# A change to a kernel

A Trainium2 kernel in Tile. Each change is traced through the code before it is run; then its result is given, and at the end why.

## The inputs

From the reference program:

~~~python
D_MODEL = 2048
BATCH = 1
SEQ = 1024
DEPTH = 1
D_MIX = D_MODEL
D_A = D_MIX // 2
CHUNK = 128
A_GROUPS = 8
A_GROUP_W = D_A // A_GROUPS
D_B = D_MIX - D_A
HEAD_DIM = 64
N_Q_HEADS = D_B // HEAD_DIM
N_KV_HEADS = 4
Q_PER_KV = N_Q_HEADS // N_KV_HEADS
D_KV = N_KV_HEADS * HEAD_DIM
WINDOW = 128
BLOCK = WINDOW
ROPE_THETA = 10000.0
NORM_EPS = 1e-5
SPLIT_SIZES = (D_A, D_A, D_A, D_B, D_KV, D_KV, D_B)
D_IN = sum(SPLIT_SIZES)
kernel_name = "hymba_gmlp_swa_sink_adaln"
_first_inputs = setup_inputs
_narrow_inputs = setup_inputs
~~~

The reference program's inputs, by name, type and shape:

~~~text
x: float32 [1, 1024, 2048]
c: float32 [1, 2048]
w_ada: float32 [1, 2048, 6144]
b_ada: float32 [1, 6144]
norm_g: float32 [1, 2048]
w_in: float32 [1, 2048, 5632]
ln_v_g: float32 [1, 1024]
ln_v_b: float32 [1, 1024]
w_spatial: float32 [1, 8, 128, 128]
b_spatial: float32 [1, 8, 128]
sinks: float32 [1, 16]
w_out: float32 [1, 2048, 2048]
w_ada_final: float32 [2048, 4096]
b_ada_final: float32 [4096]
final_norm_g: float32 [2048]
~~~

## The kernel

This version passes the check below.

~~~python
from collections import deque
from contextlib import ExitStack, nullcontext
import numpy as np
import concourse.bass as bass
import concourse.tile as tile
from concourse import mybir
from concourse._compat import with_exitstack
F32 = mybir.dt.float32
F32R = mybir.dt.float32r
AF = mybir.ActivationFunctionType
ALU = mybir.AluOpType
P = 128
D = 2048
S = 1024
HALF = 512
KT = D // P
EPS = 1e-5
NEG = -1e30
NF = 14
NR = 40
GROUPS = ["u0", "u1", "kv", "q0", "q1", "va0", "va1", "zb0", "zb1", "za0", "za1"]
GI = {g: i for i, g in enumerate(GROUPS)}
ADA = {"scale": 0, "shift": 1, "gate": 2, "scale_f": 3, "shift_f": 4}
C_G, C_B, C_FG, C_LG, C_LB, NCOL = 0, 16, 96, 112, 120, 128
def R(t):
    return t.bitcast(F32R)
@with_exitstack
def hybrid_layer(ctx: ExitStack, tc: tile.TileContext, A, out):
    nc = tc.nc
    sp, act, dve, pool, pe = nc.sync, nc.scalar, nc.vector, nc.gpsimd, nc.tensor
    sb = ctx.enter_context(tc.tile_pool(name="sb", bufs=1))
    psum = ctx.enter_context(tc.tile_pool(name="psum", bufs=1, space=bass.MemoryType.PSUM))
    dram = ctx.enter_context(tc.tile_pool(name="dram", bufs=1, space=bass.MemoryType.DRAM))
    def st(shape, name):
        return sb.tile(shape, F32, tag=name, name=name)
    smalls, turn = {}, {}
    def sm(w, tag, bufs=4, p=P):
        i = turn.get(tag, 0)
        turn[tag] = i + 1
        key = (tag, i % bufs)
        if key not in smalls:
            smalls[key] = st([p, w], f"{tag}_s{i}")
        return smalls[key]
    banks8 = {t: [psum.tile([P, 512], F32, tag=f"{t}{i}", name=f"{t}{i}") for i in range(4)] for t in ("mm", "att")}
    def four(tag):
        return banks8[tag]
    sc_bank, pt_bank, pv_bank = banks8["att"][:2], banks8["att"][2], banks8["att"][3]
    cols = st([P, NCOL], "cols")
    cb = st([P, D], "cb")
    ident = st([P, P], "ident")
    mask = st([P, 256], "mask")
    ones = st([P, P], "ones")
    tril = st([P, P], "tril")
    snk = st([P, 16], "snk")
    nsnk = st([P, 16], "nsnk")
    mhalf = st([P, 4], "mhalf")
    scale_c = st([P, KT], "scale_c")
    shift_c = st([P, KT], "shift_c")
    gate_c = st([P, KT], "gate_c")
    scf_c = st([P, KT], "scf_c")
    shf_c = st([P, KT], "shf_c")
    corr = st([P, 16], "corr")
    corr2 = st([P, 8], "corr2")
    rx = [st([P, 4], f"rx{h}") for h in range(2)]
    ssx = st([P, 8], "ssx")
    w_raw = [st([P, 2, 512], f"wr{i}") for i in range(3)]
    w_hi = [st([P, 512], f"wh{i}") for i in range(3)]
    w_lo = [st([P, 512], f"wl{i}") for i in range(3)]
    ring = [st([P, 1024], f"ring{i}") for i in range(3)]
    K1 = [st([P, 640], f"k1_{j}") for j in range(4)]
    K2 = [st([P, 640], f"k2_{j}") for j in range(4)]
    V = [st([P, 4, P], f"v{j}") for j in range(5)]
    Y = [st([P, 2, 512], f"y{j}") for j in range(8)]
    F = [st([P, 512], f"t{i}") for i in range(NF)]
    free = deque(F)
    free_r = deque(st([P, 512], f"r{i}") for i in range(NR))
    cs, pring, tt, zz, misc = F[0:2], F[2:5], F[5:9], F[9:13], F[13]
    def al():
        return free.popleft()
    def fr(*ts):
        free.extend(ts)
    def alr():
        return free_r.popleft()
    def frr(*ts):
        free_r.extend(ts)
    rows_d = dram.tile([5, KT, P], F32, name="rows_d")
    raws = list(w_raw)
    nw = [0, 0]
    lo_pool = [False]
    ahead = [False]
    def boost():
        return tc.high_priority() if ahead[0] else nullcontext()
    def chunk(src):
        r = raws[nw[0] % len(raws)]
        nw[0] += 1
        with boost():
            if nw[0] < 3:
                for i in range(2):
                    sp.dma_start(out=r[:, i, :], in_=src[:, i, :])
            else:
                sp.dma_start(out=r, in_=src)
        return r
    def split_w(r, kk, keep=None, on_pool=False):
        i = nw[1] % 3
        nw[1] += 1
        with boost():
            if keep is not None:
                act.activation(R(keep[:, :256]), r[:, kk, 256:], AF.Copy)
                dve.tensor_tensor(R(keep[:, 256:512]), r[:, kk, 256:], keep[:, :256], op=ALU.subtract)
                act.activation(R(w_hi[i][:, :256]), r[:, kk, :256], AF.Copy)
                dve.tensor_tensor(R(w_lo[i][:, :256]), r[:, kk, :256], w_hi[i][:, :256], op=ALU.subtract)
                return R(w_hi[i]), R(w_lo[i])
            act.activation(R(w_hi[i]), r[:, kk, :], AF.Copy)
            (pool if on_pool else dve).tensor_tensor(R(w_lo[i]), r[:, kk, :], w_hi[i], op=ALU.subtract)
        return R(w_hi[i]), R(w_lo[i])
    nr = [0]
    rings = list(ring)
    def next_ring():
        i = nr[0]
        nr[0] += 1
        return rings[i % len(rings)]
    def mod_col(kind, kt, dst, cuts=(1, 1)):
        acc = C_B + 16 * ADA[kind] + kt
        prev = cols[:, acc:acc + 1]
        for hf in range(2):
            t, n = next_ring(), 1024 // cuts[hf]
            sp.dma_start(out=t, in_=A["ada"][ADA[kind], kt][:, hf * 1024:hf * 1024 + 1024])
            for i in range(cuts[hf]):
                o = dst if hf and i == cuts[1] - 1 else sm(1, "pc")
                w = t[:, n * i:n * i + n]
                c0 = hf * 1024 + n * i
                dve.tensor_tensor_reduce(w, w, cb[:, c0:c0 + n], scale=1.0, scalar=prev,
                                         op0=ALU.mult, op1=ALU.add, accum_out=o)
                prev = o
            yield
    def x_stat(t):
        for hf in range(2):
            r = next_ring()
            sp.dma_start(out=r, in_=A["xn"][4 + t][:, hf * 1024:hf * 1024 + 1024])
            act.activation(r, r, AF.Square, accum_out=ssx[:, 2 * t + hf:2 * t + hf + 1])
            yield
    def rstd_cols(dst, ss, n):
        dve.tensor_scalar(ss, ss, 1.0 / n, EPS, op0=ALU.mult, op1=ALU.add)
        pool.tensor_tensor(dst, ss, mhalf[:, :dst.shape[1]], op=ALU.pow)
    def spread(cols_, b, dst, dg):
        for t in range(4):
            dve.tensor_scalar(dg[:, t * P:t * P + P], ident, cols_[:, t:t + 1], None, op0=ALU.mult)
        for t in range(4):
            pe.matmul(b[:, t * P:t * P + P], lhsT=ones, rhs=dg[:, t * P:t * P + P], start=True, stop=True)
        act.activation(dst, b, AF.Copy)
    def to_row(i, c):
        pe.transpose(pv_bank[:KT, :P], c, ident)
        t = sm(P, "row", bufs=1, p=KT)
        act.activation(t, pv_bank[:KT, :P], AF.Copy)
        sp.dma_start(out=rows_d[i], in_=t)
    def load_row(i, pc, t):
        src = rows_d[i].rearrange("k p -> (k p)")[pc * 512:pc * 512 + 512]
        sp.dma_start(out=t, in_=src.partition_broadcast(P))
        return t
    def mm3(o, lh, ll, rh, rl, first, last):
        pe.matmul(o, lhsT=lh, rhs=rh, start=first, stop=False)
        pe.matmul(o, lhsT=lh, rhs=rl, start=False, stop=False)
        pe.matmul(o, lhsT=ll, rhs=rh, start=False, stop=last)
    Hh, Hl = [None] * KT, [None] * KT
    def feature_major(ps, c, W, kt):
        w = slice(c * P, c * P + P)
        mm3(ps, W[0][:, w], W[1][:, w], R(Hh[kt]), R(Hl[kt]), kt == 0, kt == KT - 1)
    def token_major(ps, t, W, kt, w, opens=True, closes=True):
        tk = slice(t * P, t * P + P)
        mm3(ps, R(Hh[kt])[:, tk], R(Hl[kt])[:, tk], W[0][:, w], W[1][:, w], opens and kt == 0, closes and kt == KT - 1)
    def kt_step(g, banks, W, kt):
        if g == "kv":
            for c in range(2):
                feature_major(banks[c], c, W, kt)
            for t in range(4):
                token_major(banks[2 + t // 2][:, (t % 2) * 256:(t % 2) * 256 + 256], t, W, kt, slice(256, 512),
                            t % 2 == 0, t % 2 == 1)
        elif g in ("va0", "va1"):
            for t in range(4):
                token_major(banks[t], t, W, kt, slice(0, 512))
        else:
            for c in range(4):
                feature_major(banks[c], c, W, kt)
    bg = deque()
    def soon():
        return tc.high_priority(600)
    side = []
    credit = [0.0, 0.0]
    def tick():
        credit[0] += credit[1]
        while credit[0] >= 1 and side:
            credit[0] -= 1
            try:
                next(side[0])
                settle()
            except StopIteration:
                side.pop(0)
    def drain():
        while side:
            credit[0] = 1
            tick()
    def background(n):
        while n > 0 and bg:
            try:
                next(bg[0])
                n -= 1
            except StopIteration:
                bg.popleft()
    def project(gs, tags, per_kt=None, bgn=None, after_kt=None, pool_lo=(), steps=None):
        banks = {g: four(t) for g, t in zip(gs, tags)}
        raw = {}
        for kt, g in steps or [(kt, g) for kt in range(KT) for g in gs]:
            if g == gs[0] and per_kt is not None:
                per_kt(kt)
            if (g, kt // 2) not in raw:
                raw[g, kt // 2] = chunk(A["win"][GI[g], kt // 2])
            W = split_w(raw[g, kt // 2], kt % 2, on_pool=lo_pool[0] or (g in pool_lo and kt > 1))
            kt_step(g, banks[g], W, kt)
            if g == gs[-1]:
                if after_kt is not None:
                    after_kt(kt)
                tick()
                if bgn and kt % 2:
                    background(bgn[kt // 2 % len(bgn)])
        return banks
    def grab(dst, ps):
        with tc.high_priority():
            act.activation(dst, ps, AF.Copy)
    def rope(X1, X2, ta, tb, cos, sin):
        dve.tensor_tensor(ta, X1, cos, op=ALU.mult)
        pool.tensor_tensor(tb, X2, sin, op=ALU.mult)
        dve.tensor_tensor(ta, ta, tb, op=ALU.subtract)
        dve.tensor_tensor(tb, X1, sin, op=ALU.mult)
        pool.tensor_tensor(X2, X2, cos, op=ALU.mult)
        dve.tensor_tensor(X2, X2, tb, op=ALU.add)
        act.activation(R(X1), ta, AF.Copy)
        dve.tensor_tensor(R(ta), ta, X1, op=ALU.subtract)
        act.activation(R(tb), X2, AF.Copy)
        dve.tensor_tensor(R(X2), X2, tb, op=ALU.subtract)
        return X1, tb, ta, X2
    def k_stack(parts, j):
        h1, h2, l1, l2 = parts
        rs = slice(32 * j, 32 * j + 32)
        for k, (a, b) in ((K1[j], (h1, h2)), (K2[j], (l1, l2))):
            for r, s in enumerate((a, b, a, b)):
                sp.dma_start(out=k[32 * r:32 * r + 32, P:], in_=s[rs])
    def q_stack(parts, pair):
        Q = [alr() for _ in range(2)]
        for i in range(2):
            hh = 2 * pair + i
            for r, s in enumerate(parts):
                sp.dma_start(out=Q[i][32 * r:32 * r + 32], in_=s[32 * hh:32 * hh + 32])
        return Q
    def v_stage(ps):
        for t in range(4):
            src = ps[t // 2][:, (t % 2) * 256:(t % 2) * 256 + 256].rearrange("p (k d) -> p k d", k=4)
            v = V[1 + t]
            act.activation(R(v[:, :, 0:64]), src, AF.Copy)
            dve.tensor_tensor(R(v[:, :, 64:128]), src, v[:, :, 0:64], op=ALU.subtract)
    def scores(h, kv, pair, n, Q):
        i0 = turn.get("sc", 0)
        turn["sc"] = i0 + 1
        h0 = 4 * kv + 2 * pair
        sps, p = sc_bank[i0 % 2], pring[i0 % len(pring)]
        lo = P if h == 0 and n == 0 else 0
        mk = mask[:, lo:]
        nm, d2, e2, r2 = sm(2, "nm"), sm(2, "d2"), sm(2, "e2"), sm(2, "r2")
        ps = [p[:, 256 * i + lo:256 * i + 256] for i in range(2)]
        os = [sps[:, 256 * i + lo:256 * i + 256] for i in range(2)]
        ks = slice(n * P + lo, n * P + 256)
        for i in range(2):
            q = R(Q[i])[:, n * P:n * P + P]
            pe.matmul(os[i], lhsT=q, rhs=R(K1[kv])[:, ks], start=True, stop=False)
            pe.matmul(os[i], lhsT=q, rhs=R(K2[kv])[:, ks], start=False, stop=True)
        with soon():
            for i in range(2):
                dve.tensor_tensor_reduce(ps[i], os[i], mk, scale=-0.125, scalar=nsnk[:, h0 + i:h0 + i + 1],
                                         op0=ALU.add, op1=ALU.min, accum_out=nm[:, i:i + 1])
            dve.tensor_tensor(e2, snk[:, h0:h0 + 2], nm, op=ALU.add)
            for i in range(2):
                act.activation(ps[i], ps[i], AF.Exp, bias=nm[:, i:i + 1], scale=-1.0, accum_out=d2[:, i:i + 1])
            act.activation(e2, e2, AF.Exp)
            dve.tensor_tensor(d2, d2, e2, op=ALU.add)
            dve.reciprocal(r2, d2)
            act.activation(ps[0], ps[0], AF.Copy, scale=r2[:, 0:1])
            dve.tensor_tensor(ps[1], ps[1], r2[:, 1:2].broadcast_to((P, 256 - lo)), op=ALU.mult)
        return p, lo // P
    def probs_t(p, j0):
        for j in range(j0, 2):
            for i in range(2):
                c = 256 * j + P * i
                pe.transpose(pt_bank[:, c:c + P], p[:, 256 * i + P * j:256 * i + P * j + P], ident)
        ph, pl = alr(), alr()
        with soon():
            w = slice(256 * j0, 512)
            act.activation(R(ph[:, w]), pt_bank[:, w], AF.Copy)
            dve.tensor_tensor(R(pl[:, w]), pt_bank[:, w], ph[:, w], op=ALU.subtract)
        return ph, pl, j0
    def values(kv, pair, n, ph, pl, j0):
        pv = pv_bank
        for j in range(j0, 2):
            v = R(V[n + j])[:, kv, :]
            pe.matmul(pv[:, :256], lhsT=v, rhs=R(ph)[:, 256 * j:256 * j + 256], start=j == j0, stop=False)
            pe.matmul(pv[:, :256], lhsT=v, rhs=R(pl)[:, 256 * j:256 * j + 256], start=False, stop=j == 1)
        frr(ph, pl)
        y = Y[4 + kv][:, pair, n * P:n * P + P]
        tmp = sm(P, "av", bufs=2)
        with soon():
            act.activation(tmp[:64], pv[64:, :P], AF.Copy)
            act.activation(tmp[64:], pv[:64, P:256], AF.Copy)
            dve.tensor_tensor(y[:64], pv[:64, :P], tmp[:64], op=ALU.add)
            dve.tensor_tensor(y[64:], pv[64:, P:256], tmp[64:], op=ALU.add)
    def x_pair(kv):
        return Y[4 + kv][:, 0, :], Y[4 + kv][:, 1, :]
    def tpair(i):
        return tt[2 * (i % 2)], tt[2 * (i % 2) + 1]
    Qs, parts = {}, {}
    def rope_q(kv):
        parts[kv] = rope(*x_pair(kv), *tpair(kv), *cs)
    def stack(kv, pair):
        Qs[kv, pair] = q_stack(parts[kv], pair)
    done = [0]
    def attention(h):
        units = [(kv, pair, n) for kv in range(4) for pair in range(2) for n in range(4)]
        p, pt = {}, {}
        for s_ in range(len(units) + 3):
            if 0 <= s_ - 2 < len(units):
                pt[s_ - 2] = probs_t(*p.pop(s_ - 2))
            if 0 <= s_ - 3:
                values(*units[s_ - 3], *pt.pop(s_ - 3))
                done[0] = s_ - 2
            if s_ < len(units):
                kv, pair, n = units[s_]
                p[s_] = scores(h, kv, pair, n, Qs[kv, pair])
                if n == 3:
                    frr(*Qs.pop((kv, pair)))
                    if kv < 3:
                        stack(kv + 1, pair)
                if pair == 0 and n == 2 and kv < 3:
                    rope_q(kv + 1)
            yield
    spat_d = dram.tile([2, P, 1024], F32, name="spat_d")
    def prep_spatial(h):
        wsp, rg = ring[:2]
        if h:
            sp.dma_start(out=wsp, in_=spat_d[0])
            sp.dma_start(out=rg, in_=spat_d[1])
            return wsp, rg
        sp.dma_start(out=wsp.rearrange("p (g t) -> p g t", g=8), in_=A["wsT"])
        sp.dma_start(out=rg, in_=A["bs"].rearrange("g t -> (g t)").partition_broadcast(P))
        dve.tensor_tensor(wsp.rearrange("p (g t) -> p g t", g=8), wsp.rearrange("p (g t) -> p g t", g=8),
                          tril.unsqueeze(1).broadcast_to((P, 8, P)), op=ALU.mult)
        for q in range(2):
            b = sc_bank[q]
            for i in range(4):
                pe.matmul(b[:, i * P:i * P + P], lhsT=ones, rhs=wsp[:, (4 * q + i) * P:(4 * q + i + 1) * P], start=True, stop=True)
            for i in range(4):
                g = 4 * q + i
                ri = rg[:, g * P:g * P + P]
                dve.scalar_tensor_tensor(ri, b[:, i * P:i * P + P], cols[:, C_LB + g:C_LB + g + 1], ri, op0=ALU.mult, op1=ALU.add)
        sp.dma_start(out=spat_d[0], in_=wsp)
        sp.dma_start(out=spat_d[1], in_=rg)
        return wsp, rg
    def norm_v(h):
        assert not waiting
        if h == 0:
            for i in range(2):
                load_row(4, i, zz[i])
        for t in range(4):
            va = [Y[t][:, i, :] for i in range(2)]
            if h == 0:
                for i in range(2):
                    dve.scalar_tensor_tensor(va[i], va[i], rx[0][:, t:t + 1], zz[i], op0=ALU.mult, op1=ALU.add)
                yield
            stt, mv, rs = sm(12, "bst"), sm(2, "mv"), sm(1, "rs")
            for i in range(2):
                dve.bn_stats(stt[:, 6 * i:6 * i + 6], va[i])
            dve.bn_aggr(mv, stt.rearrange("p (a b) -> p a b", a=2))
            dve.tensor_scalar(mv[:, 1:2], mv[:, 1:2], EPS, None, op0=ALU.add)
            pool.tensor_tensor(rs, mv[:, 1:2], mhalf[:, :1], op=ALU.pow)
            yield
            for i in range(2):
                dve.tensor_scalar(va[i], va[i], mv[:, 0:1], rs, op0=ALU.subtract, op1=ALU.mult)
            yield
    S_ = cs + pring + tt[:3]
    def spatial(wsp, rg):
        for g in range(8):
            b = banks8["att"][g % 4]
            for t in range(4):
                pe.matmul(b[:, t * P:t * P + P], lhsT=Y[t][:, g // 4, (g % 4) * P:(g % 4) * P + P],
                          rhs=wsp[:, g * P:g * P + P], start=True, stop=True)
            dve.scalar_tensor_tensor(S_[g].rearrange("p (a b) -> p a b", a=4), b.rearrange("p (a b) -> p a b", a=4),
                                     cols[:, C_LG + g:C_LG + g + 1],
                                     rg[:, g * P:g * P + P].unsqueeze(1).broadcast_to((P, 4, P)),
                                     op0=ALU.mult, op1=ALU.add)
            if g % 2:
                yield
    waiting = []
    def z_mul(base):
        for c in range(4):
            y = Y[base + c // 2][:, c % 2, :]
            pool.tensor_tensor(y, y, zz[c], op=ALU.mult)
    def settle():
        while waiting and done[0] >= waiting[0][1]:
            z_mul(waiting.pop(0)[0])
    def silu_gate(ps, base, need=0):
        for c in range(4):
            with tc.high_priority():
                act.activation(zz[c], ps[c], AF.Silu)
        waiting.append((base, need))
        settle()
    def u_gate(ps, base, s):
        for c in range(4):
            grab(Y[base + c // 2][:, c % 2, :], ps[c])
        for c in range(4):
            y = Y[base + c // 2][:, c % 2, :]
            dve.tensor_tensor(y, y, s[c], op=ALU.mult)
    def build_h(kt, x, rb):
        sh = shift_c[:, kt:kt + 1]
        dve.scalar_tensor_tensor(x, x, scale_c[:, kt:kt + 1], rb, op0=ALU.mult, op1=ALU.mult)
        act.activation(R(Hh[kt]), x, AF.Identity, bias=sh)
        dve.scalar_tensor_tensor(R(Hl[kt]), x, sh, Hh[kt], op0=ALU.add, op1=ALU.subtract)
    ORDER = [4, 5, 6, 7, 0, 1, 2, 3]
    def split_y(js):
        for j in js:
            for i in range(2):
                a, b = alr(), alr()
                act.activation(R(a), Y[j][:, i, :], AF.Copy)
                dve.tensor_tensor(R(b), Y[j][:, i, :], a, op=ALU.subtract)
                Hh[2 * j + i], Hl[2 * j + i] = a, b
    def out_evac(ps, t, c0, w, grow, ssq, k, am):
        s = al()
        x = Y[2 * t + c0 // 1024][:, (c0 // 512) % 2, c0 % 512:c0 % 512 + w]
        dve.tensor_tensor(s[:, :w], ps, grow, op=ALU.mult)
        dve.tensor_tensor(x, x, s[:, :w], op=ALU.add)
        act.activation(s[:, :w], x, AF.Square, accum_out=ssq[:, k:k + 1])
        if am is not None:
            dve.tensor_tensor(x, x, am, op=ALU.mult)
        fr(s)
    def y_mm(ps, f, t, Wh, Wl, first, last):
        tk = slice(t * P, t * P + P)
        mm3(ps, R(Hh[f])[:, tk], R(Hl[f])[:, tk], Wh, Wl, first, last)
    x_d = dram.tile([4, P, D], F32, name="x_d")
    r0 = st([P, 4], "r0")
    def rows_bg(Am, Bm):
        for j in range(8):
            t, hf = j // 2, j % 2
            w = slice(1024 * hf, 1024 * hf + 1024)
            x = next_ring()
            sp.dma_start(out=x, in_=x_d[t][:, w])
            for i in range(2):
                xi = x[:, 512 * i:512 * i + 512]
                dve.scalar_tensor_tensor(xi, xi, r0[:, t:t + 1], Am[2 * hf + i], op0=ALU.mult, op1=ALU.mult)
                dve.tensor_tensor(xi, xi, Bm[2 * hf + i], op=ALU.add)
            sp.dma_start(out=out[t][:, w], in_=x)
            yield
    def out_phase(h):
        G = [load_row(0, c, al()) for c in range(4)]
        Am = [load_row(1, c, al()) for c in range(4)] if h else [None] * 4
        Bm = [load_row(2, c, al()) for c in range(4)] if h else [None] * 4
        for j in ORDER:
            t, hf = 4 * h + j // 2, j % 2
            sp.dma_start(out=Y[j], in_=A["xn"][t][:, hf * 1024:hf * 1024 + 1024])
        if h:
            bg.append(rows_bg(Am, Bm))
        ssq = sm(20, "ssq", bufs=1)
        for c in range(4):
            if c == 3 and h:
                break
            bk = four("att" if c % 2 == 0 else "mm")
            for pr in range(8):
                raw = chunk(A["wout"][c, pr])
                for kk in range(2):
                    W = split_w(raw, kk)
                    f = 2 * ORDER[pr] + kk
                    for t in range(4):
                        y_mm(bk[t], f, t, W[0], W[1], pr == 0 and kk == 0, pr == 7 and kk == 1)
                    if c == 3:
                        frr(Hh[f], Hl[f])
                background(pr % 2)
            for t in range(4):
                out_evac(bk[t], t, 512 * c, 512, G[c], ssq, 5 * t + c, Am[c])
        if h == 0:
            fr(*G)
            v4 = sm(4, "v4")
            dve.reduce_sum(v4, ssq.rearrange("p (t c) -> p t c", c=5)[:, :, :4], axis=mybir.AxisListType.X)
            rstd_cols(r0, v4, D)
            for j in range(8):
                sp.dma_start(out=x_d[j // 2][:, 1024 * (j % 2):1024 * (j % 2) + 1024], in_=Y[j].rearrange("p a b -> p (a b)"))
            return
        hold = [alr() for _ in range(8)] + [k[:, :512] for k in K1 + K2]
        bk = four("mm")
        for pr in range(8):
            raw = chunk(A["wout"][3, pr])
            for kk in range(2):
                W = split_w(raw, kk, hold[2 * pr + kk])
                f = 2 * ORDER[pr] + kk
                for t in range(4):
                    y_mm(bk[t][:, :256], f, t, W[0][:, :256], W[1][:, :256], pr == 0 and kk == 0, pr == 7 and kk == 1)
        for t in range(4):
            out_evac(bk[t][:, :256], t, 1536, 256, G[3][:, :256], ssq, 5 * t + 3, Am[3][:, :256])
        bk = four("att")
        for t in range(4):
            for i in range(KT):
                W = R(hold[i])
                y_mm(bk[t][:, :256], 2 * ORDER[i // 2] + i % 2, t, W[:, :256], W[:, 256:512], i == 0, i == KT - 1)
            if t == 3:
                finish_last(bk[t][:, :256], ssq, G[3][:, 256:], Am[3][:, 256:], Bm)
            else:
                out_evac(bk[t][:, :256], t, 1792, 256, G[3][:, 256:], ssq, 5 * t + 4, Am[3][:, 256:])
                finish(t, ssq, Bm)
    def scaled(x, r, b, share=False):
        if share:
            act.activation(x, x, AF.Copy, scale=r)
            pool.tensor_tensor(x, x, b, op=ALU.add)
        else:
            dve.scalar_tensor_tensor(x, x, r, b, op0=ALU.mult, op1=ALU.add)
    def finish(t, ssq, Bm):
        v, r = sm(1, "fv"), sm(1, "frs")
        dve.reduce_sum(v, ssq[:, 5 * t:5 * t + 5], axis=mybir.AxisListType.X)
        rstd_cols(r, v, D)
        for hf in range(2):
            for i in range(2):
                scaled(Y[2 * t + hf][:, i, :], r, Bm[2 * hf + i], bool(hf and i))
            sp.dma_start(out=out[4 + t][:, hf * 1024:hf * 1024 + 1024], in_=Y[2 * t + hf].rearrange("p a b -> p (a b)"))
    def finish_last(ps, ssq, G, Am, Bm):
        pre, v, r, s = sm(1, "fpre"), sm(1, "fv"), sm(1, "frs"), al()
        dve.reduce_sum(pre, ssq[:, 15:19], axis=mybir.AxisListType.X)
        x = Y[7][:, 1, 256:]
        dve.tensor_tensor(s[:, :256], ps, G, op=ALU.mult)
        dve.tensor_tensor(x, x, s[:, :256], op=ALU.add)
        dve.tensor_tensor_reduce(s[:, :256], x, x, scale=1.0, scalar=pre, op0=ALU.mult, op1=ALU.add, accum_out=v)
        rstd_cols(r, v, D)
        dve.tensor_tensor(x, x, Am, op=ALU.mult)
        fr(s)
        for c0, w in ((0, 512), (1536, 512), (512, 512), (1024, 512)):
            c, o = c0 // 512, c0 % 512
            x = Y[6 + c // 2][:, c % 2, o:o + w]
            scaled(x, r, Bm[c][:, o:o + w], c0 == 1536)
            sp.dma_start(out=out[7][:, c0:c0 + w], in_=x)
    pool.memset(ones, 1.0)
    sp.dma_start(out=cb[:1, 1024:], in_=A["c"][1024:].unsqueeze(0))
    act.dma_start(out=cb[:, :1024], in_=A["c"][:1024].partition_broadcast(P))
    act.activation(cb[:, :1024], cb[:, :1024], AF.Silu)
    for q in range(2, 4):
        w = slice(512 * q, 512 * q + 512)
        pe.matmul(banks8["att"][q], lhsT=ones[:1, :], rhs=cb[:1, w], start=True, stop=True)
        act.activation(cb[:, w], banks8["att"][q], AF.Silu)
    dve.memset(mhalf, -0.5)
    sp.dma_start(out=cols, in_=A["cols"])
    dve.tensor_scalar(cols[:, C_B:C_B + 16], cols[:, C_B:C_B + 16], 1.0, None, op0=ALU.add)
    dve.tensor_scalar(cols[:, C_B + 48:C_B + 64], cols[:, C_B + 48:C_B + 64], 1.0, None, op0=ALU.add)
    X = [F[i // 2] if i % 2 == 0 else Y[4 + i // 4][:, (i // 2) % 2, :] for i in range(KT)]
    acc, rb, sq = F[8], F[9], F[10:12]
    rings = ring + [y.rearrange("p a b -> p (a b)") for y in Y[1:4]]
    raws = w_raw + Y[:1]
    def g1_kt(kt):
        if kt == 2:
            sp.dma_start(out=ident, in_=A["ident"])
        for _ in mod_col("scale", kt, scale_c[:, kt:kt + 1], (1, 1) if kt else (1, 2)):
            pass
        sp.dma_start(out=X[kt], in_=A["xT"][0, kt])
        Hh[kt], Hl[kt] = alr(), alr()
        a = scale_c[:, kt:kt + 1]
        dve.tensor_tensor(a, a, cols[:, C_G + kt:C_G + kt + 1], op=ALU.mult)
        act.activation(R(Hh[kt]), X[kt], AF.Copy, scale=a)
        dve.scalar_tensor_tensor(R(Hl[kt]), X[kt], a, Hh[kt], op0=ALU.mult, op1=ALU.subtract)
        if kt == 0:
            act.activation(acc, X[kt], AF.Square)
        else:
            q = sq[kt % 2]
            act.activation(q, X[kt], AF.Square)
            pool.tensor_tensor(acc, acc, q, op=ALU.add)
    vb = project(["va0", "va1"], ["mm", "att"], per_kt=g1_kt, pool_lo=("va0",),
                 steps=[(kt, g) for kt in range(KT - 2) for g in ("va0", "va1")]
                 + [(kt, g) for g in ("va0", "va1") for kt in (KT - 2, KT - 1)])
    rings = list(ring)
    raws = list(w_raw)
    nr[0] = nw[0] = 0
    def g1_evac(i, t):
        grab(Y[t][:, i, :], vb[("va0", "va1")[i]][t])
    g1_evac(0, 0)
    with tc.high_priority():
        b = banks8["mm"][0]
        for t in range(4):
            pe.matmul(b[:, t:t + 1], lhsT=acc[:, t * P:t * P + P], rhs=ones[:, :1], start=True, stop=True)
        v4 = sm(4, "v4")
        dve.tensor_scalar(v4, b[:, :4], 1.0 / D, EPS, op0=ALU.mult, op1=ALU.add)
        pool.tensor_tensor(rx[0], v4, mhalf, op=ALU.pow)
        spread(rx[0], b, rb, sq[0])
    for i in range(2):
        for t in range(4):
            if i + t:
                g1_evac(i, t)
    def g2_kt(kt):
        for _ in mod_col("shift", kt, shift_c[:, kt:kt + 1]):
            pass
        build_h(kt, X[kt], rb)
    kq = project(["kv", "q0"], ["att", "mm"], per_kt=g2_kt, pool_lo=('q0',))
    sp.dma_start(out=tril, in_=A["tril"])
    sp.dma_start(out=mask, in_=A["mask"])
    sp.dma_start(out=snk, in_=A["sinks"].partition_broadcast(P))
    dve.tensor_scalar(nsnk, snk, -1.0, None, op0=ALU.mult)
    def gate_bg():
        for kt in range(KT):
            yield from mod_col("gate", kt, gate_c[:, kt:kt + 1])
        to_row(0, gate_c)
        for t in range(4):
            yield from x_stat(t)
    def corr_bg():
        to_row(3, shift_c)
        for pc in range(4):
            load_row(3, pc, misc)
            for c2 in range(4):
                t = next_ring()
                sp.dma_start(out=t, in_=A["wvaT"][pc, c2])
                for i in range(2):
                    c = 2 * c2 + i
                    acc_ = corr[:, c:c + 1] if pc % 2 else corr2[:, c:c + 1]
                    prev = 0.0 if pc == 0 else (corr2 if pc % 2 else corr)[:, c:c + 1]
                    ti = t[:, 512 * i:512 * i + 512]
                    dve.tensor_tensor_reduce(ti, ti, misc, scale=1.0, scalar=prev,
                                             op0=ALU.mult, op1=ALU.add, accum_out=acc_)
                yield
        to_row(4, corr)
    def final_bg():
        for kt in range(KT):
            yield from mod_col("scale_f", kt, scf_c[:, kt:kt + 1])
        dve.tensor_tensor(scf_c, scf_c, cols[:, C_FG:C_FG + 16], op=ALU.mult)
        to_row(1, scf_c)
        for kt in range(KT):
            yield from mod_col("shift_f", kt, shf_c[:, kt:kt + 1])
        to_row(2, shf_c)
    dve.memset(corr, 0.0)
    bg.append(corr_bg())
    bg.append(gate_bg())
    def half(h, kq):
        ahead[0] = True
        done[0], credit[0], credit[1] = 0, 0.0, 0.0
        for i, n in enumerate(("cos", "sin")):
            sp.dma_start(out=cs[i], in_=A[n][h])
        for i in range(2):
            grab(zz[2 + i], kq["kv"][i])
        def q_grab(ps, kvs):
            for i in range(4):
                grab(x_pair(kvs[i // 2])[i % 2], ps[i])
        q_grab(kq["q0"], (0, 1))
        kparts = rope(zz[2], zz[3], zz[0], zz[1], *cs)
        k_stack(kparts, 0)
        rope_q(0)
        stack(0, 0)
        v_stage(kq["kv"][2:])
        stack(0, 1)
        for j in range(1, 4):
            k_stack(kparts, j)
        lo_pool[0] = h == 0
        side.append(attention(h))
        def start(kt):
            if kt == 6:
                credit[0], credit[1] = 0.0, (0.74 if h == 0 else 0.58)
        q1 = project(["q1"], ["mm"], bgn=(0, 1) if h else (1,), after_kt=start)["q1"]
        q_grab(q1, (2, 3))
        if h:
            for i, g in enumerate(("va0", "va1")):
                ps = project([g], ["mm"], bgn=(0, 1))[g]
                for t in range(4):
                    grab(Y[t][:, i, :], ps[t])
        silu_gate(project(["zb0"], ["mm"], bgn=(0, 1) if h else (1, 1, 1, 1, 1, 1, 2, 1))["zb0"], 4, 16)
        ln = norm_v(h)
        def ln_step(kt):
            if kt >= 4:
                next(ln, None)
        zb1 = project(["zb1"], ["mm"], bgn=(h,), after_kt=ln_step)["zb1"]
        for _ in ln:
            pass
        silu_gate(zb1, 6, 32)
        rings[:] = ring[2:]
        wr = prep_spatial(h)
        side.append(spatial(*wr))
        ps = project(["u0"], ["mm"], bgn=(h,))["u0"]
        drain()
        rings[:] = ring
        lo_pool[0] = False
        u_gate(ps, 0, S_[:4])
        u_gate(project(["u1"], ["mm"], bgn=(2 - h,))["u1"], 2, S_[4:])
        silu_gate(project(["za0"], ["mm"], bgn=(2 - h,))["za0"], 0)
        def release(kt):
            frr(Hh[kt], Hl[kt])
        ps = project(["za1"], ["mm"], bgn=(2 - h,), after_kt=release)["za1"]
        split_y((4, 5, 6, 7))
        split_y((0, 1))
        silu_gate(ps, 2)
        split_y((2, 3))
        background(1000)
        if h:
            fr(*[cb[:, 512 * i:512 * i + 512] for i in range(4)])
        out_phase(h)
    half(0, kq)
    bg.append(final_bg())
    v4 = sm(4, "v4")
    sx = ssx.rearrange("p (t two) -> p t two", two=2)
    dve.tensor_tensor(v4, sx[:, :, 0], sx[:, :, 1], op=ALU.add)
    rstd_cols(rx[1], v4, D)
    rb, dg = al(), al()
    with tc.high_priority():
        spread(rx[1], pt_bank, rb, dg)
    fr(dg)
    for kt in range(KT):
        x = al()
        sp.dma_start(out=x, in_=A["xT"][1, kt])
        Hh[kt], Hl[kt] = alr(), alr()
        build_h(kt, x, rb)
        fr(x)
    fr(rb)
    for j in range(4):
        act.activation(R(K1[j][:, :P]), K1[j][:, 512:], AF.Copy)
        act.activation(R(K2[j][:, :P]), K2[j][:, 512:], AF.Copy)
    V[0], V[4] = V[4], V[0]
    kq = project(["kv"], ["att"], bgn=(1,))
    kq.update(project(["q0"], ["mm"], bgn=(1,)))
    half(1, kq)
def kernel(x, c, w_ada, b_ada, norm_g, w_in, ln_v_g, ln_v_b, w_spatial, b_spatial,
           sinks, w_out, w_ada_final, b_ada_final, final_norm_g):
    import concourse.bacc as bacc
    from concourse.bass_utils import run_bass_kernel_spmd
    def col(v):
        return np.asarray(v).reshape(-1, P).T
    x = np.asarray(x).reshape(S, D)
    w_ada = np.asarray(w_ada)[0]
    w_fin = np.asarray(w_ada_final)
    b_ada = np.asarray(b_ada)[0]
    b_fin = np.asarray(b_ada_final)
    w_in = np.asarray(w_in)[0]
    w_out = np.asarray(w_out)[0]
    parts = [w_ada[:, D:2 * D], w_ada[:, :D], w_ada[:, 2 * D:], w_fin[:, D:], w_fin[:, :D]]
    biases = [b_ada[D:2 * D], b_ada[:D], b_ada[2 * D:], b_fin[D:], b_fin[:D]]
    ada = np.stack([p.T.reshape(KT, P, D) for p in parts])
    cols = np.concatenate([col(np.asarray(norm_g)[0])] + [col(b) for b in biases]
                          + [col(final_norm_g), col(np.asarray(ln_v_g)[0]), col(np.asarray(ln_v_b)[0])], axis=1)
    u, va, za = w_in[:, :1024], w_in[:, 1024:2048], w_in[:, 2048:3072]
    q, k, v, zb = w_in[:, 3072:4096], w_in[:, 4096:4352], w_in[:, 4352:4608], w_in[:, 4608:]
    qp = q.reshape(D, 4, 4, 2, 32).transpose(0, 1, 3, 2, 4).reshape(D, 1024)
    kp = k.reshape(D, 4, 2, 32).transpose(0, 2, 1, 3).reshape(D, 256)
    blocks = {"u0": u[:, :512], "u1": u[:, 512:], "kv": np.concatenate([kp, v], 1), "q0": qp[:, :512], "q1": qp[:, 512:],
              "va0": va[:, :512], "va1": va[:, 512:], "zb0": zb[:, :512], "zb1": zb[:, 512:],
              "za0": za[:, :512], "za1": za[:, 512:]}
    win = np.stack([blocks[g].reshape(8, 2, P, 512).transpose(0, 2, 1, 3) for g in GROUPS])
    wout = w_out.reshape(8, 2, P, 4, 512).transpose(3, 0, 2, 1, 4)[:, [4, 5, 6, 7, 0, 1, 2, 3]]
    inv = (np.float32(10000.0) ** (-np.arange(0, 64, 2, dtype=np.float32) / np.float32(64))).astype(np.float32)
    ang = (np.arange(S, dtype=np.float32)[:, None] * inv[None, :]).astype(np.float32)
    cos = np.tile(np.cos(ang).T, (4, 1)).reshape(P, 2, 512).transpose(1, 0, 2)
    sin = np.tile(np.sin(ang).T, (4, 1)).reshape(P, 2, 512).transpose(1, 0, 2)
    qi, kj = np.arange(P)[:, None], np.arange(256)[None, :]
    rel = qi + P - kj
    ok = (rel >= 0) & (rel < P)
    mask = np.where(ok, 0.0, NEG).astype(np.float32)
    arrays = {
        "xT": x.T.reshape(KT, P, 2, 512).transpose(2, 0, 1, 3),
        "xn": x.reshape(8, P, D),
        "c": np.asarray(c).reshape(D),
        "ada": ada,
        "cols": cols,
        "wvaT": va.T.reshape(4, 2, P, 4, 512).transpose(3, 0, 2, 1, 4).reshape(4, 4, P, 1024),
        "win": win,
        "wout": wout,
        "wsT": np.asarray(w_spatial)[0].transpose(2, 0, 1),
        "bs": np.asarray(b_spatial)[0],
        "sinks": np.asarray(sinks)[0],
        "cos": cos, "sin": sin, "mask": mask,
        "ident": np.eye(P, dtype=np.float32),
        "tril": np.triu(np.ones((P, P), np.float32)),
    }
    arrays = {n: np.ascontiguousarray(a) for n, a in arrays.items()}
    nc = bacc.Bacc("TRN2", target_bir_lowering=False, num_devices=1, dynamic_dma_scratch_size=1024)
    A = {n: nc.dram_tensor(n, a.shape, mybir.dt.from_np(a.dtype), kind="ExternalInput").ap() for n, a in arrays.items()}
    out = nc.dram_tensor("out", (8, P, D), F32, kind="ExternalOutput").ap()
    with tile.TileContext(nc) as tc:
        hybrid_layer(tc, A, out)
    r = run_bass_kernel_spmd(nc, [arrays], core_ids=[0])
    return r.results[0]["out"].reshape(1, S, D)
~~~

## The check

Each version is built for the chip and then run in the instruction-level simulator with its race detector on. The run must end, and the outputs must be finite and agree with the reference within bounds. A version can fail by a data race, a semaphore race, a deadlock, NaN or inf, wrong values, a read of memory that it has not written, or a refusal by the build. The simulator fills memory that was never written with NaN and refuses most reads of bytes that still belong to an earlier tile. Tile gives a tile its slot at its first write; tiles of one tag take their slots in the order in which the code first writes them, while other ready work may be reordered; a deadlock over slots is found when the kernel is built.

## Change 1, to the kernel above

~~~diff
--- before.py
+++ after.py
@@ -63,10 +63,9 @@
     corr2 = st([P, 8], "corr2")
     rx = [st([P, 4], f"rx{h}") for h in range(2)]
     ssx = st([P, 8], "ssx")
-    w_raw = [st([P, 2, 512], f"wr{i}") for i in range(3)]
+    slots = deque(st([P, 2, 512], f"ld{i}") for i in range(6))
     w_hi = [st([P, 512], f"wh{i}") for i in range(3)]
     w_lo = [st([P, 512], f"wl{i}") for i in range(3)]
-    ring = [st([P, 1024], f"ring{i}") for i in range(3)]
     K1 = [st([P, 640], f"k1_{j}") for j in range(4)]
     K2 = [st([P, 640], f"k2_{j}") for j in range(4)]
     V = [st([P, 4, P], f"v{j}") for j in range(5)]
@@ -84,14 +83,16 @@
     def frr(*ts):
         free_r.extend(ts)
     rows_d = dram.tile([5, KT, P], F32, name="rows_d")
-    raws = list(w_raw)
     nw = [0, 0]
+    def slot():
+        slots.rotate(-1)
+        return slots[-1]
     lo_pool = [False]
     ahead = [False]
     def boost():
         return tc.high_priority() if ahead[0] else nullcontext()
     def chunk(src):
-        r = raws[nw[0] % len(raws)]
+        r = slot()
         nw[0] += 1
         with boost():
             if nw[0] < 3:
@@ -113,17 +114,13 @@
             act.activation(R(w_hi[i]), r[:, kk, :], AF.Copy)
             (pool if on_pool else dve).tensor_tensor(R(w_lo[i]), r[:, kk, :], w_hi[i], op=ALU.subtract)
         return R(w_hi[i]), R(w_lo[i])
-    nr = [0]
-    rings = list(ring)
-    def next_ring():
-        i = nr[0]
-        nr[0] += 1
-        return rings[i % len(rings)]
+    def flat(t):
+        return t.rearrange("p a b -> p (a b)")
     def mod_col(kind, kt, dst, cuts=(1, 1)):
         acc = C_B + 16 * ADA[kind] + kt
         prev = cols[:, acc:acc + 1]
         for hf in range(2):
-            t, n = next_ring(), 1024 // cuts[hf]
+            t, n = flat(slot()), 1024 // cuts[hf]
             sp.dma_start(out=t, in_=A["ada"][ADA[kind], kt][:, hf * 1024:hf * 1024 + 1024])
             for i in range(cuts[hf]):
                 o = dst if hf and i == cuts[1] - 1 else sm(1, "pc")
@@ -135,7 +132,7 @@
             yield
     def x_stat(t):
         for hf in range(2):
-            r = next_ring()
+            r = flat(slot())
             sp.dma_start(out=r, in_=A["xn"][4 + t][:, hf * 1024:hf * 1024 + 1024])
             act.activation(r, r, AF.Square, accum_out=ssx[:, 2 * t + hf:2 * t + hf + 1])
             yield
@@ -340,8 +337,8 @@
                     rope_q(kv + 1)
             yield
     spat_d = dram.tile([2, P, 1024], F32, name="spat_d")
-    def prep_spatial(h):
-        wsp, rg = ring[:2]
+    def prep_spatial(h, held):
+        wsp, rg = map(flat, held)
         if h:
             sp.dma_start(out=wsp, in_=spat_d[0])
             sp.dma_start(out=rg, in_=spat_d[1])
@@ -446,7 +443,7 @@
         for j in range(8):
             t, hf = j // 2, j % 2
             w = slice(1024 * hf, 1024 * hf + 1024)
-            x = next_ring()
+            x = flat(slot())
             sp.dma_start(out=x, in_=x_d[t][:, w])
             for i in range(2):
                 xi = x[:, 512 * i:512 * i + 512]
@@ -552,8 +549,7 @@
     dve.tensor_scalar(cols[:, C_B + 48:C_B + 64], cols[:, C_B + 48:C_B + 64], 1.0, None, op0=ALU.add)
     X = [F[i // 2] if i % 2 == 0 else Y[4 + i // 4][:, (i // 2) % 2, :] for i in range(KT)]
     acc, rb, sq = F[8], F[9], F[10:12]
-    rings = ring + [y.rearrange("p a b -> p (a b)") for y in Y[1:4]]
-    raws = w_raw + Y[:1]
+    slots.extend(Y[:4])
     def g1_kt(kt):
         if kt == 2:
             sp.dma_start(out=ident, in_=A["ident"])
@@ -574,9 +570,8 @@
     vb = project(["va0", "va1"], ["mm", "att"], per_kt=g1_kt, pool_lo=("va0",),
                  steps=[(kt, g) for kt in range(KT - 2) for g in ("va0", "va1")]
                  + [(kt, g) for g in ("va0", "va1") for kt in (KT - 2, KT - 1)])
-    rings = list(ring)
-    raws = list(w_raw)
-    nr[0] = nw[0] = 0
+    for y in Y[:4]:
+        del slots[[i for i, t in enumerate(slots) if t is y][0]]
     def g1_evac(i, t):
         grab(Y[t][:, i, :], vb[("va0", "va1")[i]][t])
     g1_evac(0, 0)
@@ -612,7 +607,7 @@
         for pc in range(4):
             load_row(3, pc, misc)
             for c2 in range(4):
-                t = next_ring()
+                t = flat(slot())
                 sp.dma_start(out=t, in_=A["wvaT"][pc, c2])
                 for i in range(2):
                     c = 2 * c2 + i
@@ -674,12 +669,12 @@
         for _ in ln:
             pass
         silu_gate(zb1, 6, 32)
-        rings[:] = ring[2:]
-        wr = prep_spatial(h)
+        held = [slots.popleft(), slots.popleft()]
+        wr = prep_spatial(h, held)
         side.append(spatial(*wr))
         ps = project(["u0"], ["mm"], bgn=(h,))["u0"]
         drain()
-        rings[:] = ring
+        slots.extend(held)
         lo_pool[0] = False
         u_gate(ps, 0, S_[:4])
         u_gate(project(["u1"], ["mm"], bgn=(2 - h,))["u1"], 2, S_[4:])
~~~

### Trace

1. The hunks in order.
 - Allocation: `w_raw` (3 x [P, 2, 512]) and `ring` (3 x [P, 1024]) go; a deque `slots` of 6 x [P, 2, 512], tags `ld0`..`ld5`, comes.
 - `slot()` rotates the deque by one and returns the last entry; `chunk` draws from it and `raws` goes.
 - `next_ring`, `nr` and `rings` go; `flat(t)` views a slot as [P, 1024].
 - `mod_col`, `x_stat`, `rows_bg` and `corr_bg` use `flat(slot())`.
 - `prep_spatial(h, held)` takes its two buffers from the caller.
 - First projection: `slots.extend(Y[:4])`, then the four Y tiles are deleted by identity. The reset of `nr[0]` and `nw[0]` goes.
 - `half`: two slots are popped before `prep_spatial` and extended back after `drain()`.
 No PSUM bank, semaphore or DRAM tile is touched.

2. Space. Before: 3 x 4096 + 3 x 4096 = 24576 bytes per partition. After: 6 x 4096 = 24576. Both shapes are 4096 bytes, so padding does not differ. Each tile has a tag of its own in a pool with `bufs=1` and one `tile()` call, so no tile waits for another's release. Closed.

3. Names. The old uses of `ring` were `next_ring`, `prep_spatial`, the `rings` assignment for the first projection and its reset, and the two `rings[:]` lines in `half`; each is rewritten or removed. Apart from the lines that first define them, `w_raw` and `raws` stood in `chunk` and the two assignments around the first projection; both are gone. `nr` is gone with its reset. The signature of `prep_spatial` and its one call both have `held`. `slots` is never rebound in `hybrid_layer`, only mutated, so the closures see one deque. The comprehension's `t` is its own and `y` is the loop's tile.

4. Rotation. With [a,b,c,d,e,f], `slots.rotate(-1)` gives [b,c,d,e,f,a] and `slots[-1]` is a. The next call gives b. With N entries a buffer comes back on the N-th call after its own. The question for every user is whether a buffer is drawn again, in code order, before its last read in code order. Tile orders physical accesses from that code order, so only a clobber in code order could give wrong data.

5. First projection, 10 slots. At kt=0: `mod_col("scale", 0, ...)` draws calls 1 and 2, then `chunk` for va0 draws 3 and for va1 draws 4. At kt=1: calls 5 and 6, then `split_w(raw[...], 1)` reads buffers 3 and 4. Buffer 3 is next drawn at call 13. A middle pair, kt=6 and 7, repeats the pattern of 6 calls per pair. The tail orders va0 at 14, 15, then va1 at 14, 15: two calls, va0's chunk, two calls, then va1's chunk, which is used at once for both kk. The largest gap between draw and last read is 3 further calls, below 10. Closed.

6. Are the Y tiles legal as slots here? `X` takes `Y[4 + i // 4]`, that is Y[4] to Y[7], while the slots take Y[0] to Y[3]; they are disjoint. `flat` on Y is the same rearrange as the former `rings` entries, and `r[:, i, :]` in `chunk` fits [P, 2, 512]. Both the direct and the flat view name the same bytes of one tile, and the tracker works on those accesses.

7. Removal. `for y in Y[:4]: del slots[[...][0]]`: each Y tile is in the deque once, since rotation only permutes it. Identity with `is` finds it, and a deque supports deletion by index. Six `ld` entries remain. `grab(Y[t][:, i, :], ...)` then writes Y after every slot read has been traced, so write-after-read edges stand. Could a later draw still hand out Y? No: all four are deleted before `g1_evac`.

8. Reset of `nw`. `nw[0]` now only selects `if nw[0] < 3:`. After the first projection it stays above 3, so later chunks take the single DMA `out=r, in_=src` where the reset once made the next two chunks go in two halves. Source `A["win"][g, pair]` is [P, 2, 512] either way, with the same bytes. `nw[1]`, which indexes `w_hi` and `w_lo`, was never reset by that line.

9. Second projection, 6 slots, the tightest place. At kt=0: shift calls 1, 2; kv chunk 3; q0 chunk 4. At kt=1: calls 5, 6; then kk=1 reads buffers 3 and 4. At kt=2: calls 7, 8 reuse buffers 1 and 2, and chunks 9, 10 reuse buffers 3 and 4, whose reads are behind. Exactly six calls per pair, and the last pair is the same. `bgn` is None, so no other draw comes between. Closed.

10. Projections with background work. `tick()` runs on every kt, between the two reads of a raw chunk. Does anything in `side` draw a slot? `attention` and `spatial` draw none, `settle` calls `z_mul` on Y and zz, and `norm_v` loads into zz. `background` runs only under `if bgn and kt % 2`, after the odd read. In `out_phase`, `background(pr % 2)` follows the kk loop. Even the burst of 2 per pair lies between chunks.

11. Does any generator keep a slot across a `yield`? `mod_col` reduces t before yielding and carries only `prev`, a small column. `x_stat` squares r first. `corr_bg` finishes both halves of t. `rows_bg` issues its store before yielding; a later DMA load into that slot waits for the store's completion through the tracked dependency. None of these four keeps one.

12. The held pair. `held = [slots.popleft(), slots.popleft()]` leaves 4. During `prep_spatial` and project u0 the draws are 8 chunks, plus 1 background per pair for h=1. With 4 slots, a chunk drawn at call m is read at once and at the next kt, with no draw between. Can one of the held buffers be drawn? No, both are outside the deque. Pending reads of their former contents precede the new writes in code order.

13. Life of `wsp` and `rg`. `spatial` reads them up to g=7. `drain()` loops until `side` is empty, so all matmuls and `scalar_tensor_tensor` reads are traced before `slots.extend(held)`. The deque is then 6 again, each entry once, and h=1 repeats the sequence: pop, load from `spat_d`, extend.

14. Operand forms. `map(flat, held)` unpacks into two APs. `wsp.rearrange("p (g t) -> p g t", g=8)` splits a contiguous 1024 axis into 8 x 128, and slices `wsp[:, g * P:...]` are [P, 128]. The matmuls on `wsp` stay plain fp32. For the DVE in-place reduce, `w` and `cb` are both SBUF at partition 0, so the start quadrants agree, as the Trainium skill asks for two SBUF inputs (VectorE: DVE Perf Modes). The dtype and placement of every operand are unchanged.

15. Deadlock or priority? `boost()` raises the chunk DMAs once `ahead[0]` is set, and they may now share a buffer with background loads. A raised DMA still depends on earlier readers of its buffer, and every edge points backwards in code order, so no cycle forms. Two DMAs on one queue are not ordered by it, as the Trainium skill states (DMA: Bandwidth & Descriptors), but reuse always passes through a reader or store with a tracked wait. Closed.

16. Weighing. No fault was found. The riskiest access is the kk=1 read of the kv chunk in the six-slot second projection: three calls follow its draw and six would be needed to overwrite it. `r = slot()` with `kt // 2` reuse closes that. The held pair is closed by `drain()` ahead of `slots.extend(held)`. The forecast is a pass.

Verdict before the run: it passes the check (chance of passing: 94 in 100).

### Result

The version deadlocked.

~~~text
DeadlockException: Deadlock detected!
Tile r0_180 (needed by I-5522, InstTensorTensor from kernel.py::141) is waiting for a slot of tag 'r0' (without tag= or offset=, a tile's tag is its name) of pool 'sb' (bufs=1); all of that tag's slots are held by r0_137.
If the tiles on a line above must be live at the same time, raise bufs= for their tag or give some of them another tag.
  line 772, in kernel: with tile.TileContext(nc) as tc:
~~~

## Trying a fix

`r0_180` is the [P, 4] `r0`, first written by `rstd_cols(r0, v4, D)`, line 141. `r0_137` is the [P, 512] tile that `f"r{i}"` names at i=0: one tag, one slot. `free_r` recycles it through half 1, so `r0_180` must wait until then. Previously this could end: `rows_bg`, the only reader of `r0`, held only `ring` buffers, while `wout` chunks used `w_raw`. With `slot()`, chunks in `out_phase(1)` reuse buffers of `rows_bg`. Those chunks wait for its reads of `r0`, and later matmuls, some on `r0_137`, wait for the chunks: a cycle. A repair can separate the two tags. Renaming the small tile does so and keeps the shared deque; no other name in `sb` repeats.

~~~diff
--- before.py
+++ after.py
@@ -439,5 +439,5 @@
         mm3(ps, R(Hh[f])[:, tk], R(Hl[f])[:, tk], Wh, Wl, first, last)
     x_d = dram.tile([4, P, D], F32, name="x_d")
-    r0 = st([P, 4], "r0")
+    r0 = st([P, 4], "rx_out")
     def rows_bg(Am, Bm):
         for j in range(8):
~~~

With its own tag, the [P, 4] tile no longer waits for `r0_137`; every tag in `sb` then has one tile, so no slot wait is left and data edges follow code order. The new cost is 16 bytes per partition before padding. The total recounts to about 226,100 of 228,352 bytes with 32-byte padding, so it should fit. A second fault hidden behind the build stop is the remaining risk, and the slot rotation recounts cleanly. Chance of passing: 94 in 100.

The patched version passed the check.

The patched version passed, so the rename is enough, and no second fault showed behind the build stop. The patched version was not run on a chip. The patch cures the fault for the check: the small tile has a slot of its own, and no order is added. It gives up nothing of the change and costs 16 bytes per partition before padding. Renaming the `f"r{i}"` tiles would serve as well.

## Why change 1 failed

The deciding rule is Tile's: with `bufs=1`, a tile's first write waits for the last access of the tag's earlier tile, even one that stands later in the code. In `out_phase(1)` 32 tiles are `Hh`/`Hl` and 8 are in `hold`, so all 40 are read there.

The passing kernel had the same clash. Nothing in `out_phase(1)` apart from `rows_bg` drew from `ring`, so the write and its readers could be put off until the matmuls had ended.

On a chip. The build stops while the instructions are being ordered, so no program exists and nothing reaches a chip.

The trace in hindsight. Step 15 went wrong: "every edge points backwards in code order, so no cycle forms". The slot wait of a shared tag points forward, to accesses that come later in the code. Step 2 looked only at the new `ld` tags when it ruled out waiting for a release, and no step listed the other tags of `sb`. The printed `f"r{i}"` with `NR = 40` and `st([P, 4], "r0")` show the clash. Steps 10 and 11 asked only whether a slot of `rows_bg` is redrawn too early or held over a `yield`, not what its reads must wait for once `chunk` queues behind them. Step 4 likewise reduced the question to clobbering in code order. The counts of draws in steps 5, 9 and 12 hold.

To carry over. When a change merges two buffer rotations, list every tag name in the pool, generated names included, for a clash that the old separation let wait harmlessly. Then follow what each user of the merged buffers waits for, counting the slot release that depends on accesses later in the code.
